# A change to a kernel

A Trainium2 kernel in Tile. Each change is traced through the code before it is run; then its result is given, and at the end why.

## The inputs

From the reference program:

~~~python
D_MODEL = 1024
BATCH = 1
SEQ = 512
DEPTH = 2
N_MIXERS = 2
ALPHA = (2 * DEPTH) ** 0.25
BETA = (8 * DEPTH) ** -0.25
LN_EPS = 1e-5
N_A = (DEPTH + 1) // 2
N_B = DEPTH // 2
D_FF = 2816
ML_HEADS = 4
ML_DQK = D_MODEL // (2 * ML_HEADS)
ML_DV = D_MODEL // ML_HEADS
ML_QK = ML_HEADS * ML_DQK
ML_PROJ = 2 * ML_QK + 2 * D_MODEL + 4 * ML_HEADS
CHUNK = 64
HEAD_DIM = 64
N_Q_HEADS = D_MODEL // HEAD_DIM
N_KV_HEADS = 4
GROUP = N_Q_HEADS // N_KV_HEADS
WINDOW = 128
BLOCK = 128
AT_PROJ = (N_Q_HEADS + 2 * N_KV_HEADS) * HEAD_DIM
MASK_VALUE = -1e30
HG_HEADS = 4
HG_DIM = 128
HG_WIDTH = HG_HEADS * HG_DIM
HG_CHUNK = 64
NSA_HEADS = 8
NSA_KV_HEADS = 2
NSA_GROUP = NSA_HEADS // NSA_KV_HEADS
NSA_DIM = 64
NSA_WIDTH = NSA_HEADS * NSA_DIM
NSA_KV_WIDTH = NSA_KV_HEADS * NSA_DIM
CMP_LEN = 32
CMP_STRIDE = 16
CMP_HIDDEN = 256
SLC_LEN = 64
SLC_TOP = 16
SLC_QBLOCK = 32
WINDOW_2 = 512
SWA_QBLOCK = 128
N_BRANCH = 3
MIX_WIDTH = HG_WIDTH + NSA_WIDTH
ROPE_THETA = 10000.0
def setup_inputs(seed=0):
    out = dict(first_inputs(seed))
    for name, value in second_inputs(seed + 1).items():
        if name != "x":
            out[name + "_2"] = value
    return out
def setup_inputs(seed=0):
    import zlib
    import numpy as np
    out = dict(_drawn_inputs(seed))
    spreads = {}
    factors = {'ml_norm_g': 8.0,
     'at_sink': 8.0,
     'hg_lb_logits_2': 8.0,
     'q_gain_2': 7.082,
     'k_gain_2': 7.718,
     'cmp_pe_k_2': 7.852}
    for name, (base, spread) in spreads.items():
        noise = np.random.default_rng([zlib.crc32(name.encode()), seed]).standard_normal(out[name].shape)
        drawn = base * np.exp(spread * noise) if base else spread * noise
        out[name] = __import__('jax').numpy.asarray(drawn.astype(out[name].dtype))
    for name, factor in factors.items():
        out[name] = (out[name] * factor).astype(out[name].dtype)
    return out
~~~

## The kernel

This version passes the check below. Parts that the changes do not touch are left out, as marked.

~~~python
from collections import deque
from contextlib import ExitStack
import numpy as np
import concourse.bass as bass
import concourse.tile as tile
from concourse import mybir
F32 = mybir.dt.float32
F32R = mybir.dt.float32r
I32 = mybir.dt.int32
AF = mybir.ActivationFunctionType
OP = mybir.AluOpType
AX = mybir.AxisListType
PSUM = bass.MemoryType.PSUM
T = 512
D = 1024
KD = 8
NM = 22
ALPHA = (2 * 2) ** 0.25
LN_EPS = 1e-5
RMS_EPS = 1e-6
HA, HB, HT = slice(0, 256), slice(256, 512), slice(0, 512)
NEG = -1e30
SLOTS = [h for p in [(i, i + 4) for i in range(4)] + [(i + 8, i + 12) for i in range(4)] for h in p]
SLOPES = [float(np.exp2(np.float32(-8.0 * (h + 1) / 16))) for h in range(16)]
CONST = {}
# ... lines 26 to 56 stand in the diff
        nc = self.nc
        c = self.const = ctx.enter_context(tc.tile_pool(name="const", bufs=1))
        self.act = ctx.enter_context(tc.tile_pool(name="act", bufs=1))
        self.wraw = ctx.enter_context(tc.tile_pool(name="wraw", bufs=3))
        self.wsp = ctx.enter_context(tc.tile_pool(name="wsp", bufs=3))
        self.tmp = ctx.enter_context(tc.tile_pool(name="tmp", bufs=2))
        self.ps = ctx.enter_context(tc.tile_pool(name="ps", bufs=8, space=PSUM))
# ... lines 64 to 66 left out
        self.ident = c.tile([128, 128], F32, name="ident")
        ones = self.tmp.tile([128, T], F32, name="sq")[:, :128]
        nc.vector.memset(ones, 1.0)
        nc.gpsimd.affine_select(self.ident, ones, pattern=[[1, 128]], compare_op=OP.is_equal, fill=0.0, base=0,
                                channel_multiplier=-1)
        self.one1 = c.tile([128, 1], F32, name="one1")
        nc.vector.memset(self.one1, 1.0)
        self.mhalf = c.tile([128, 8], F32, name="mhalf")
# ... lines 75 to 84 stand in the diff
        at, _ = CONST[name]
        return self.cc[:, at + i:at + i + n]
    def bank(self):
        return self.ps.tile([128, T], F32, name="b")
# ... lines 89 to 96 left out
        w = self.wraw.tile([128, 1024], F32, name="wr")
# ... lines 98 to 101 left out
        h = self.wsp.tile([128, 1024], F32R, name="wh")
# ... lines 103 to 107 left out
        mm(out, wh, xh, start=start, stop=False)
        mm(out, wh, xl, start=False, stop=False)
        mm(out, wl, xh, start=False, stop=stop)
    def load_x(self, xT):
        nc = self.nc
# ... lines 113 to 126 stand in the diff
        for j in jobs:
            if j[0] == "a":
                units.append((j[1], 1024))
            else:
                units.extend((s, 2 * j[2]) for s in j[1])
        ready = deque()
# ... lines 133 to 136 left out
        for j in jobs:
# ... lines 138 to 145 left out
            else:
                n = j[2]
                ps = [self.bank() for _ in range(4)]
                mm = self.nc.tensor.matmul
                for kp in range(4):
                    h, l = nxt()
                    for i in range(2):
                        k = 2 * kp + i
                        wh, wl = h[:, i * n:(i + 1) * n], l[:, i * n:(i + 1) * n]
                        for t in range(4):
                            ts = slice(t * 128, (t + 1) * 128)
                            mm(ps[t][:, :n], self.xh[k][:, ts], wh, start=k == 0, stop=False)
                            mm(ps[t][:, :n], self.xh[k][:, ts], wl, start=False, stop=False)
# ... lines 159 to 165 stand in the diff
            hl = [hp.tile([128, T], F32R, name=f"hl{m}") for m in range(NM)]
            def gate(m, pg, pu):
                sg = hp.tile([128, T], F32, name="sg", bufs=2)
                nc.scalar.activation(sg, pg, AF.Silu)
                hf = hp.tile([128, T], F32, name="hf", bufs=2)
                nc.vector.scalar_tensor_tensor(hf, pu, half, sg, op0=OP.mult, op1=OP.mult)
                self.split(hh[m], hl[m], hf)
            gate(0, *self.pre([w_in[0, :, 0], w_in[0, :, 1]]))
            pend = {}
            def cb(m, j):
                def f(p):
                    pend[j] = p
# ... lines 178 to 214 stand in the diff
        for j, a in enumerate(parts):
            for i in range(n):
# ... lines 217 to 219 left out
    def token_rows(self, v, n):
        p = self.bank()
        for i in range(n):
            self.nc.tensor.matmul(p[:, i * 128:(i + 1) * 128], v[:, i:i + 1].to_broadcast([128, 128]), self.ident,
                                  start=True, stop=True)
# ... lines 225 to 264 stand in the diff
        v = c.tmp.tile([128, 4], F32, name="lnv")
        nc.vector.tensor_mul(v[:, :n], st[:, :n], st[:, :n])
        nc.vector.tensor_sub(v[:, :n], st[:, n:2 * n], v[:, :n])
        nc.vector.tensor_scalar(v[:, :n], v[:, :n], 0.0, LN_EPS, op0=OP.max, op1=OP.add)
# ... lines 269 to 274 stand in the diff
            xs = c.x[d][:, s]
# ... lines 276 to 313 stand in the diff
            t = c.tmp.tile([128, T], F32, name="sq")
            nc.vector.scalar_tensor_tensor(t[:, :w], c.x[d][:, s], self.g[:, d:d + 1], pb[:, :w], op0=OP.mult,
                                           op1=OP.mult)
# ... lines 317 to 333 stand in the diff
    nc, tc = c.nc, c.tc
    R = 36
    with ExitStack() as ctx:
        P = ctx.enter_context(tc.tile_pool(name="ml", bufs=1))
        hh, hl = [None] * KD, [None] * KD
        qk = [P.tile([128, T], F32, name=f"qk{i}") for i in range(8)]
# ... lines 340 to 345 left out
        done = set()
        def put_qk(i):
            def f(p):
                nc.scalar.activation(qk[i], p, AF.Copy)
                done.add(f"qk{i}")
            return f
        def put_v(g):
            def f(ps):
                for t in range(4):
                    o = v[t][:, 2 * g:2 * g + 2, 0:256]
                    i = ps[t].rearrange("p (a b) -> p a b", a=2)
                    if t % 2:
                        nc.scalar.activation(o, i, AF.Copy)
                    else:
                        nc.vector.tensor_copy(o, i)
            return f
        with tc.tile_pool(name="mlg", bufs=1) as G:
# ... lines 363 to 398 left out
            nc.vector.tensor_copy(Un[32:36], UU[32:36, :, ::-1])
            nc.vector.tensor_scalar(nM[0:32], M[0:32], -1.0, None, op0=OP.mult)
# ... lines 401 to 407 stand in the diff
            for j in range(4):
                nc.tensor.transpose(pm[:, j * R:(j + 1) * R], mn[:, j * 128:(j + 1) * 128], c.ident[:R, :R])
            nc.vector.tensor_copy(UT, pu[:, :10 * R].rearrange("p (a b) -> p a b", a=10))
            nc.scalar.activation(em, pm[:, :4 * R].rearrange("p (a b) -> p a b", a=4), AF.Exp, scale=-1.0)
        W = ctx.enter_context(tc.tile_pool(name="mlw", bufs=2))
        sig = {}
        def put_o(m):
            def f(p):
                sig[m] = W.tile([128, T], F32, name="so", bufs=4)
                nc.scalar.activation(sig[m], p, AF.Sigmoid)
                done.add(f"o{m}")
# ... lines 419 to 426 stand in the diff
                    p = c.bank()
                    r = 32 * d + h
                    nc.tensor.matmul(p, c.ident[:R, r:r + 1].to_broadcast([R, 128]), nM, start=True, stop=True)
                    b = W.tile([128, T], F32, name=f"nb{d}")
# ... lines 431 to 455 left out
                for j in range(4):
# ... lines 457 to 475 left out
                    st = W.tile([128, 6], F32, name="st")
                    nc.vector.bn_stats(st, hj)
                    mv = W.tile([128, 2], F32, name="mv")
                    nc.vector.bn_aggr(mv, st)
                    rr = W.tile([128, 2], F32, name="rr")
                    nc.vector.tensor_scalar(rr[:, 1:2], mv[:, 1:2], LN_EPS, None, op0=OP.add)
                    nc.gpsimd.tensor_tensor(rr[:, 0:1], rr[:, 1:2], c.mhalf[:, 0:1], op=OP.pow)
# ... lines 483 to 489 stand in the diff
                    so = sig.pop(m)
                    nc.vector.scalar_tensor_tensor(so, pT, c.k("ml_g", m), so, op0=OP.mult, op1=OP.mult)
                    hh[m] = P.tile([128, T], F32R, name=f"mh{m}" if i else f"qk{h}")
                    hl[m] = P.tile([128, T], F32R, name=f"ml{m}" if i else f"qk{4 + h}")
                    c.split(hh[m], hl[m], so)
                    yield 0.44
        jobs = []
        for h in range(4):
# ... lines 498 to 510 stand in the diff
                if r is not None:
                    yield r
def attn(c, w_q, w_k, w_v, w_out, post):
    nc, tc = c.nc, c.tc
    with ExitStack() as ctx:
        P = ctx.enter_context(tc.tile_pool(name="at", bufs=1))
        W = ctx.enter_context(tc.tile_pool(name="atw", bufs=4))
# ... lines 518 to 527 left out
        hh = [P.tile([128, T], F32R, name=f"ah{d}") for d in range(KD)]
        hl = [P.tile([128, T], F32R, name=f"al{d}") for d in range(KD)]
        done = set()
# ... lines 531 to 535 left out
        def put_q(i):
            def f(p):
                nc.vector.tensor_scalar(qT[i], p, 0.125, None, op0=OP.mult)
                done.add(f"q{i}")
            return f
        def put_v(ps):
            for t in range(4):
                nc.scalar.activation(v[t], ps[t][:, :256], AF.Copy)
# ... lines 544 to 550 stand in the diff
            b0, b1 = max(n - 1, 0), min(n + 2, 4)
            return b0, b1 - b0, (b0 - n + 1) * 128
        def scores(it):
            i, n, hf = it
# ... lines 555 to 559 left out
            nm, sm, _ = per[i, n]
# ... lines 561 to 611 left out
        def finish(it):
            i, n, hf = it
            if not hf or n < 3:
                return
            p = c.bank()
            for j in range(4):
                nc.tensor.transpose(p[:, j * 128:(j + 1) * 128], per.pop((i, j))[2].rearrange("p a b -> p (a b)"),
                                    c.ident)
# ... lines 620 to 629 stand in the diff
        nc, tc = c.nc, c.tc
        self.c = c
        P = self.P = ctx.enter_context(tc.tile_pool(name="b2", bufs=1))
        with tc.tile_pool(name="b2t", bufs=1) as S:
# ... lines 634 to 670 left out
            self.lb = P.tile([128, 4], F32, name="lb")
# ... lines 672 to 675 left out
    def layer(self, l, w, post):
        c = self.c
        nc, tc = c.nc, c.tc
        with ExitStack() as ctx:
            P = ctx.enter_context(tc.tile_pool(name="nm", bufs=1))
            W = ctx.enter_context(tc.tile_pool(name="nw", bufs=3))
            hh, hl = [None] * KD, [None] * KD
            F = [P.tile([128, T], F32, name=f"F{h}") for h in range(4)]
            Q = [P.tile([128, T], F32, name=f"Q{h}") for h in range(4)]
            K = [P.tile([128, T], F32, name=f"K{h}") for h in range(4)]
# ... lines 686 to 691 left out
            KcT = P.tile([128, 31], F32, name="KcT")
# ... lines 693 to 702 stand in the diff
            CQ, SQ = P.tile([128, 2, 4, 64], F32, name="hv2").rearrange("p a t c -> a p t c")
            CC = P.tile([31, 64], F32, name="CC")
            SC = P.tile([31, 64], F32, name="SC")
            def table(C, S, g, co, si, shape):
# ... lines 707 to 717 left out
            done = set()
            def rope(src, C, S, scale):
                R, a, b, _ = src.shape
                n = a * b
                sq = W.tile([128, T], F32, name="rsq", bufs=1)[:R, :64 * n].rearrange("p (a b c) -> p a b c", a=a, b=b)
                nc.scalar.activation(sq, src, AF.Square)
                ss = W.tile([128, 16], F32, name="rss")[:R]
                nc.vector.tensor_reduce(ss[:, :n].rearrange("p (a b) -> p a b", a=a), sq, axis=AX.X, op=OP.add)
                nc.vector.tensor_scalar(ss[:, :n], ss[:, :n], 1.0 / 64, RMS_EPS, op0=OP.mult, op1=OP.add)
                nc.gpsimd.tensor_tensor(ss[:, 8:8 + n], ss[:, :n], c.mhalf[:R, :n], op=OP.pow)
                r = ss[:, 8:8 + n]
                if scale != 1.0:
                    nc.vector.tensor_scalar(r, r, scale, None, op0=OP.mult)
                out = W.tile([128, T], F32, name="ro", bufs=2)[:R, :64 * n]
                o = out.rearrange("p (a b c) -> p a b c", a=a, b=b)
                hb = [R, a, b, 32]
                nc.vector.tensor_mul(o, src, C[:, :, None, :].to_broadcast([R, a, b, 64]))
                nc.vector.tensor_mul(sq[..., :32], src[..., 32:], S[:, :, None, :32].to_broadcast(hb))
                nc.vector.tensor_mul(sq[..., 32:], src[..., :32], S[:, :, None, 32:].to_broadcast(hb))
                nc.vector.tensor_add(o, o, sq)
                o3 = out.rearrange("p (n c) -> p n c", c=64)
                nc.vector.tensor_mul(o3, o3, r[:, :, None].to_broadcast([R, n, 64]))
                return out
            def put_f(h):
                def f(p):
                    nc.scalar.activation(F[h], p, AF.Sigmoid)
                    if l:
                        nc.vector.tensor_scalar(F[h], F[h], self.lb1[:, h:h + 1], self.lb[:, h:h + 1], op0=OP.mult,
                                                op1=OP.add)
                    nc.vector.tensor_scalar(K[h], F[h], -1.0, 1.0, op0=OP.mult, op1=OP.add)
                return f
            def put_hq(h):
                def f(p):
                    nc.scalar.activation(Q[h], p, AF.Silu)
                return f
            def put_hi(ps):
# ... lines 754 to 777 stand in the diff
            def compress(v, X):
                ph = [c.bank() for _ in range(2)]
                for i4 in range(4):
                    w1 = c.raw(w["w1"][v, i4], 1024)
                    for ii in range(4):
                        i = 4 * i4 + ii
# ... lines 784 to 798 stand in the diff
                        src = p[64 * g:64 * g + 64]
                        for par in range(2):
                            for half in range(2):
                                tok = tokens(src, 16 * half + par)
                                nc.vector.tensor_add(
                                    X[64 * par:64 * par + 64, 8 * half:8 * half + 8, g * 31:(g + 1) * 31], tok,
                                    pe[64 * g:64 * g + 64, v, 16 * half + par:16 * half + par + 15:2, None]
                                    .to_broadcast([64, 8, 31]))
                return f
# ... lines 808 to 810 left out
            def levels(hs):
# ... lines 812 to 855 left out
                for h in hs:
                    p = c.bank()
                    for i in range(2):
                        nc.tensor.matmul(p[:, i * 256:(i + 1) * 256], K[h][:, 128 * i:128 * i + 128], Q[h][:, 256:],
                                         start=True, stop=True)
# ... lines 861 to 866 stand in the diff
                    for j, terms in enumerate((
# ... lines 868 to 875 left out
                    pv = p.rearrange("p (j v) -> p j v", j=4)
                    sq = W.tile([128, T], F32, name="rsq", bufs=1)
                    nc.scalar.activation(sq, p, AF.Square)
                    ss = W.tile([128, 16], F32, name="rss")
                    nc.vector.tensor_reduce(ss[:, :4], sq.rearrange("p (j v) -> p j v", j=4), axis=AX.X, op=OP.add)
                    nc.vector.tensor_scalar(ss[:, :4], ss[:, :4], 1.0 / 128, RMS_EPS, op0=OP.mult, op1=OP.add)
                    nc.gpsimd.tensor_tensor(ss[:, 8:12], ss[:, :4], c.mhalf[:, :4], op=OP.pow)
# ... lines 883 to 889 stand in the diff
                    nc.vector.scalar_tensor_tensor(o, pt, c.k("hg_g", l), G[h], op0=OP.mult, op1=OP.mult)
                    hh[h] = P.tile([128, T], F32R, name=f"K{h}")
                    hl[h] = P.tile([128, T], F32R, name=f"Q{h}")
                    c.split(hh[h], hl[h], o)
                    yield 0.44
            G = {}
            def put_hg(h):
                def f(p):
                    G[h] = P.tile([128, T], F32, name=f"F{h}")
                    nc.scalar.activation(G[h], p, AF.Silu)
                    done.add(f"hg{h}")
                return f
            def hgrn():
                yield from levels((0, 1))
# ... lines 904 to 910 stand in the diff
                    pv = p[:, :128].rearrange("p (i k) -> p i k", i=4)[..., :31]
                    for i in range(4):
                        nc.tensor.matmul(pv[:, i], QT[64 * g:64 * g + 64, i, ts], KcT[64 * g:64 * g + 64, :],
# ... lines 914 to 916 left out
                nc.vector.tensor_reduce(mx, ev, axis=AX.X, op=OP.max)
                nc.vector.tensor_sub(ev, ev, mx[:, :, None].to_broadcast([128, 8, 31]))
                nc.scalar.activation(ev, ev, AF.Exp)
                nc.vector.tensor_reduce(SMC[:, n].rearrange("p g i -> p (g i)"), ev, axis=AX.X, op=OP.add)
# ... lines 921 to 932 stand in the diff
                i, n, u = it
# ... lines 934 to 938 left out
                nm, sm, _ = per[i, n]
# ... lines 940 to 949 left out
            def turn(it):
                i, n, u = it
                sc = U[it]
                pt = c.bank()
# ... lines 954 to 993 left out
            def finish(it):
# ... lines 995 to 998 left out
                for j in range(4):
                    nc.tensor.transpose(p[:, j * 128:(j + 1) * 128],
                                        per.pop((i, j))[2].rearrange("p a b -> p (a b)"), c.ident)
                n = P.tile([128, 2, T], F32R, name=f"n{i}")
# ... lines 1003 to 1032 stand in the diff
        c = Core(ctx, tc, d["consts"])
        nc = tc.nc
# ... lines 1035 to 1054 stand in the diff
def _rt(a, n):
    K, N = a.shape
    return np.ascontiguousarray(a.reshape(K // 256, 2, 128, N // n, n).transpose(3, 0, 2, 1, 4)).reshape(
# ... lines 1058 to 1060 left out
def _bc(a):
    return np.broadcast_to(a.reshape(1, -1), (128, a.size))
def _rope_tables():
    half = 32
# ... lines 1065 to 1070 left out
def pack(I):
    I = {k: np.asarray(v) for k, v in I.items()}
# ... lines 1073 to 1075 left out
    def put(name, a, rows=128):
        at, n = CONST[name]
        cc[:rows, at:at + n] = a
# ... lines 1079 to 1089 left out
    put("sink", _bc(I["at_sink"][0][SLOTS]))
    put("mix_g", _vec(I["norm_mix_2"]))
    put("ffn_g", _vec(I["norm_ffn_2"]))
    put("hg_g", _vec(I["hg_gnorm_2"]))
# ... lines 1094 to 1104 stand in the diff
    put("w2", w2.transpose(3, 0, 1, 2, 4).reshape(128, 512))
    d["consts"] = cc
    def w_in(a):
# ... lines 1108 to 1110 left out
    def w_out(a):
# ... lines 1112 to 1119 left out
    d["ml_out"] = _ct(I["ml_w_out"][0])
    at = I["at_w_in"][0]
    cols = np.concatenate([np.arange(h * 64, h * 64 + 64) for h in SLOTS])
    d["at_q"], d["at_k"] = _ct(at[:, :1024][:, cols]), _ct(at[:, 1024:1280])
# ... lines 1124 to 1130 stand in the diff
        b["hf"].append(_ct(w[:, 512:1024]))
        b["hi"].append(_rt(w[:, 1024:1536], 512)[0])
        b["hg"].append(_ct(w[:, 1536:2048]))
        b["nq"].append(_rt(w[:, 2048:2560][:, heads], 512)[0])
        b["c"].append(_ct(w[:, 2560:2816]))
        ksl, vsl, ksw, vsw = (w[:, 2816 + 128 * i:2944 + 128 * i] for i in range(4))
        b["kk"].append(_rt(np.concatenate([ksl, ksw, w[:, 3328:3352]], 1), 280)[0])
        b["vv"].append(_rt(np.concatenate([vsl, vsw], 1), 256)[0])
# ... lines 1139 to 1144 stand in the diff
    return d
def kernel(**inputs):
# ... lines 1147 to 1158 left out
~~~

## The check

Each version is built for the chip and then run in the instruction-level simulator with its race detector on. The run must end, and the outputs must be finite and agree with the reference within bounds. A version can fail by a data race, a semaphore race, a deadlock, NaN or inf, wrong values, a read of memory that it has not written, or a refusal by the build. The simulator fills memory that was never written with NaN and refuses most reads of bytes that still belong to an earlier tile. Tile gives a tile its slot at its first write; tiles of one tag take their slots in the order in which the code first writes them, while other ready work may be reordered; a deadlock over slots is found when the kernel is built.

## Change 1, to the kernel above

~~~diff
--- before.py
+++ after.py
@@ -26,31 +26,11 @@
 def _lay():
     at = 0
     for name, n in (("ln_g", 48), ("ln_b", 48), ("gate_b", 1), ("ml_g", 8), ("sink", 16), ("mix_g", 16), ("ffn_g", 16),
-                    ("hg_g", 2), ("lb", 8), ("pe", 128), ("q_gain", 128), ("k_gain", 384), ("cos", 128), ("sin", 128),
-                    ("ccos", 32), ("csin", 32), ("w2", 512)):
+                    ("hg_g", 2), ("lb", 8), ("pe", 128), ("ccos", 32), ("csin", 32), ("w2", 512)):
         CONST[name] = (at, n)
         at += n
     return at
 NC_CONST = _lay()
-def streams(done, *gens):
-    st = [[g, total, 0.0, None] for g, total in gens]
-    while st:
-        ready = [s for s in st if s[3] is None or s[3] in done]
-        assert ready, [s[3] for s in st]
-        s = min(ready, key=lambda s: s[2] / s[1])
-        s[3] = None
-        try:
-            r = next(s[0])
-        except StopIteration:
-            st.remove(s)
-            continue
-        if isinstance(r, str):
-            s[3] = r
-        else:
-            s[2] += r
-def drain(g):
-    for _ in g:
-        pass
 class Core:
     def __init__(self, ctx, tc, consts):
         self.tc, self.nc = tc, tc.nc
@@ -75,10 +55,52 @@
         nc.vector.memset(self.mhalf, -0.5)
         self.onec = c.tile([128, 1], F32, name="onec")
         nc.vector.memset(self.onec, 1.0 / D)
-        self.o768 = c.tile([128, 1], F32, name="o768")
-        nc.vector.memset(self.o768, 1.0 / 768)
+        self.pivot = {}
+        for n in (4, 6):
+            self.pivot[n] = c.tile([128, 1], F32, name=f"pivot{n}")
+            nc.vector.memset(self.pivot[n], 1.0 / (128 * n))
+        self.clock, self.side = 0.0, []
         self.cc = c.tile([128, NC_CONST], F32, name="cc")
         self.consts = consts
+    def later(self, gen, tag=None):
+        self.side.append([self.clock, gen, tag])
+        self.tick(0.0)
+    def tick(self, cost):
+        self.clock += cost
+        for s in list(self.side):
+            while s in self.side and s[0] <= self.clock:
+                d = next(s[1], None)
+                if d is None:
+                    self.side.remove(s)
+                else:
+                    s[0] = self.clock + d
+    def flush(self, *tags):
+        while mine := [s for s in self.side if not tags or s[2] in tags]:
+            s = min(mine, key=lambda s: s[0])
+            if next(s[1], None) is None:
+                self.side.remove(s)
+    def run(self, *gens):
+        now = 0.0
+        st = [[g, w, 0.0, None] for g, w in gens]
+        while st:
+            ready = [s for s in st if s[3] is None or s[3]()]
+            if not ready:
+                assert self.side
+                self.flush()
+                continue
+            s = min(ready, key=lambda s: s[2])
+            if s[3] is not None:
+                s[2], s[3] = max(s[2], now), None
+                continue
+            now = max(now, s[2])
+            r = next(s[0], None)
+            if r is None:
+                st.remove(s)
+            elif callable(r):
+                s[3] = r
+            else:
+                s[2] += r / s[1]
+                self.tick(r)
     def load_consts(self):
         self.nc.sync.dma_start(self.cc, self.consts)
     def k(self, name, i=0, n=1):
@@ -113,14 +135,16 @@
         for d in range(KD):
             nc.sync.dma_start(self.x[d], xT[:, d])
             self.split(self.xh[d], self.xl[d], self.x[d], act=d % 2 == 0)
-    def pre(self, srcs, ws=None):
+    def pre(self, srcs):
         ws = [self.weights(s) for s in srcs]
         ps = [self.bank() for _ in srcs]
         for s in (HA, HB):
+            self.flush(s.start)
             for k in range(KD):
                 ks = slice(k * 128, (k + 1) * 128)
                 for (h, l), p in zip(ws, ps):
                     self.mm3(p[:, s], h[:, ks], l[:, ks], self.xh[k][:, s], self.xl[k][:, s], k == 0, k == KD - 1)
+                    self.tick(0.33)
         return ps
     def gemms(self, jobs):
         units = deque()
@@ -159,7 +183,7 @@
                             mm(ps[t][:, :n], self.xl[k][:, ts], wh, start=False, stop=k == KD - 1)
                             yield 0.65 * n / 512
                 j[3](ps)
-    def ffn(self, w_in, w_out, half, post):
+    def ffn(self, w_in, w_out, half, post, tail=2):
         nc, tc = self.nc, self.tc
         with tc.tile_pool(name="h", bufs=1) as hp:
             hh = [hp.tile([128, T], F32R, name=f"hh{m}") for m in range(NM)]
@@ -178,37 +202,38 @@
                     if j:
                         gate(m, pend[0], p)
                 return f
-            drain(self.gemms([("a", w_in[m, :, j], cb(m, j)) for m in range(1, NM) for j in range(2)]))
-            self.out_gemm(w_out, hh, hl, NM, post)
-    def out_gemm(self, w_out, hh, hl, nk, post):
+            self.run((self.gemms([("a", w_in[m, :, j], cb(m, j)) for m in range(1, NM) for j in range(2)]), 1.0))
+            self.out_gemm(w_out, hh, hl, NM, post, tail)
+    def out_gemm(self, w_out, hh, hl, nk, post, tail=2):
         nc = self.nc
         groups = [list(range(i, min(i + 8, nk))) for i in range(0, nk, 8)]
-        for h in post:
-            h.begin(self)
+        post.begin(self)
         def cols(o, d, s):
             for g in groups:
                 h, l = self.weights(w_out[d, :, g[0] * 128:(g[-1] + 1) * 128], len(g) * 128)
                 for i, k in enumerate(g):
                     ks = slice(i * 128, (i + 1) * 128)
                     self.mm3(o, h[:, ks], l[:, ks], hh[k][:, s], hl[k][:, s], k == 0, k == nk - 1)
-        def res(p, d, s):
-            nc.vector.scalar_tensor_tensor(self.x[d][:, s], self.x[d][:, s], post[0].scale, p, op0=OP.mult, op1=OP.add)
-        for d in range(6):
+                    self.tick(0.65 * (s.stop - s.start) / T)
+        head = KD - tail
+        for d in range(head):
             p = self.bank()
             cols(p, d, HT)
-            res(p, d, HT)
-            post[0].early(self, d)
-        post[0].mid(self)
-        ps = {s.start: self.bank() for s in (HA, HB)}
+            nc.vector.scalar_tensor_tensor(self.x[d], self.x[d], post.scale, p, op0=OP.mult, op1=OP.add)
+            post.early(self, d, head)
+        self.later(post.mid(self, head), "mid")
         for s in (HA, HB):
-            p = ps[s.start]
-            for i, d in enumerate((6, 7)):
-                cols(p[:, i * 256:(i + 1) * 256], d, s)
-            for i, d in enumerate((6, 7)):
-                res(p[:, i * 256:(i + 1) * 256], d, s)
-            post[0].tail(self, s)
-            for h in post[1:]:
-                h.whole(self, s)
+            ps = [self.bank() for _ in range(tail // 2)]
+            at = [(d, ps[(d - head) // 2][:, (d - head) % 2 * 256:(d - head) % 2 * 256 + 256])
+                  for d in range(head, KD)]
+            for d, o in at:
+                cols(o, d, s)
+            self.flush("mid")
+            for d, o in at:
+                post.join(self, d, s, o)
+            self.later(post.tail(self, s, head), s.start)
+        if post.final:
+            self.flush()
     def token_sums(self, parts, s):
         n = (s.stop - s.start) // 128
         p = self.bank()
@@ -225,40 +250,39 @@
         return p
 class LN:
     scale = ALPHA
-    def __init__(self, c, i):
-        self.g, self.b = c.k("ln_g", 8 * i, 8), c.k("ln_b", 8 * i, 8)
+    final = False
+    def __init__(self, c, i, then=None):
+        self.g, self.b, self.then = c.k("ln_g", 8 * i, 8), c.k("ln_b", 8 * i, 8), then
     def begin(self, c):
         self.s1 = c.lnp.tile([128, T], F32, name="lns1")
         self.s2 = c.act.tile([128, T], F32, name="lns2")
         self.pv = c.lnp.tile([128, T], F32, name="lnpv")
-    def early(self, c, d):
+        if self.then:
+            self.then.begin(c)
+    def early(self, c, d, head):
         if d == 1:
             c.nc.vector.tensor_add(self.s1, c.x[0], c.x[1])
         elif d > 1:
             c.nc.vector.tensor_add(self.s1, self.s1, c.x[d])
-    def mid(self, c):
+    def mid(self, c, head):
         nc = c.nc
+        yield 3.0
         p = c.bank()
-        nc.tensor.matmul(p, c.o768.to_broadcast([128, 128]), self.s1, start=True, stop=True)
+        nc.tensor.matmul(p, c.pivot[head].to_broadcast([128, 128]), self.s1, start=True, stop=True)
         nc.scalar.activation(self.pv, p, AF.Copy)
-        nc.vector.scalar_tensor_tensor(self.s1, self.pv, -6.0, self.s1, op0=OP.mult, op1=OP.add)
-        for d in range(6):
+        for d in range(head, KD):
+            nc.vector.scalar_tensor_tensor(c.x[d], c.x[d], ALPHA, self.pv, op0=OP.mult, op1=OP.subtract)
+        nc.vector.scalar_tensor_tensor(self.s1, self.pv, -float(head), self.s1, op0=OP.mult, op1=OP.add)
+        for d in range(head):
             nc.vector.tensor_sub(c.x[d], c.x[d], self.pv)
-            self.square(c, d, HT)
-    def square(self, c, d, s):
+            square(c, self.s2, d, HT)
+    def join(self, c, d, s, p):
+        c.nc.vector.tensor_add(c.x[d][:, s], c.x[d][:, s], p)
+        square(c, self.s2, d, s)
+        c.nc.vector.tensor_add(self.s1[:, s], self.s1[:, s], c.x[d][:, s])
+    def tail(self, c, s, head):
         nc = c.nc
-        if d == 0:
-            nc.scalar.activation(self.s2[:, s], c.x[d][:, s], AF.Square)
-        else:
-            q = c.tmp.tile([128, T], F32, name="sq")
-            nc.scalar.activation(q[:, s], c.x[d][:, s], AF.Square)
-            nc.vector.tensor_add(self.s2[:, s], self.s2[:, s], q[:, s])
-    def tail(self, c, s):
-        nc = c.nc
-        for d in (6, 7):
-            nc.vector.tensor_sub(c.x[d][:, s], c.x[d][:, s], self.pv[:, s])
-            self.square(c, d, s)
-            nc.vector.tensor_add(self.s1[:, s], self.s1[:, s], c.x[d][:, s])
+        yield 4.0
         p, n = c.token_sums([self.s1, self.s2], s)
         st = c.tmp.tile([128, 8], F32, name="lnst")
         nc.vector.tensor_copy(st[:, :2 * n], p[:, :2 * n])
@@ -269,6 +293,7 @@
         r = c.tmp.tile([128, 8], F32, name="lnr")
         nc.gpsimd.tensor_tensor(r[:, :n], v[:, :n], c.mhalf[:, :n], op=OP.pow)
         nc.vector.tensor_mul(r[:, n:2 * n], st[:, :n], r[:, :n])
+        yield 3.0
         pb = c.token_rows(r, 2 * n)
         w = n * 128
         for d in range(KD):
@@ -276,38 +301,44 @@
             nc.vector.tensor_mul(xs, xs, pb[:, :w])
             nc.vector.tensor_sub(xs, xs, pb[:, w:2 * w])
             nc.scalar.activation(xs, xs, AF.Identity, bias=self.b[:, d:d + 1], scale=self.g[:, d:d + 1])
-            if not self.last:
+            if not self.then:
                 c.split(c.xh[d][:, s], c.xl[d][:, s], xs)
-    last = False
+        if self.then:
+            for d in range(KD):
+                square(c, self.then.s2, d, s)
+            yield 12.0
+            yield from self.then.tail(c, s, head)
+def square(c, acc, d, s):
+    nc = c.nc
+    if d == 0:
+        nc.scalar.activation(acc[:, s], c.x[d][:, s], AF.Square)
+    else:
+        q = c.tmp.tile([128, T], F32, name="sq")
+        nc.scalar.activation(q[:, s], c.x[d][:, s], AF.Square)
+        nc.vector.tensor_add(acc[:, s], acc[:, s], q[:, s])
 class RMS:
     scale = 1.0
+    final = False
     def __init__(self, gain, pool=None):
         self.g, self.pool = gain, pool
     def begin(self, c):
         self.s2 = self.pool.tile([128, T], F32, name="rms2") if self.pool else c.act.tile([128, T], F32, name="lns2")
-    def early(self, c, d, s=HT):
+    def early(self, c, d, head):
+        square(c, self.s2, d, HT)
+    def mid(self, c, head):
+        yield 0.0
+    def join(self, c, d, s, p):
+        c.nc.vector.tensor_add(c.x[d][:, s], c.x[d][:, s], p)
+        square(c, self.s2, d, s)
+    def tail(self, c, s, head):
         nc = c.nc
-        if d == 0:
-            nc.scalar.activation(self.s2[:, s], c.x[d][:, s], AF.Square)
-        else:
-            q = c.tmp.tile([128, T], F32, name="sq")
-            nc.scalar.activation(q[:, s], c.x[d][:, s], AF.Square)
-            nc.vector.tensor_add(self.s2[:, s], self.s2[:, s], q[:, s])
-    def mid(self, c):
-        pass
-    def whole(self, c, s):
-        for d in range(6):
-            self.early(c, d, s)
-        self.tail(c, s)
-    def tail(self, c, s):
-        nc = c.nc
-        for d in (6, 7):
-            self.early(c, d, s)
+        yield 2.5
         p, n = c.token_sums([self.s2], s)
         v = c.tmp.tile([128, 4], F32, name="lnv")
         nc.vector.tensor_scalar(v[:, :n], p[:, :n], RMS_EPS, None, op0=OP.add)
         r = c.tmp.tile([128, 8], F32, name="lnr")
         nc.gpsimd.tensor_tensor(r[:, :n], v[:, :n], c.mhalf[:, :n], op=OP.pow)
+        yield 2.0
         pb = c.token_rows(r, n)
         w = n * 128
         for d in range(KD):
@@ -317,17 +348,20 @@
             c.split(c.xh[d][:, s], c.xl[d][:, s], t[:, :w])
 class Out:
     scale = 1.0
+    final = True
     def __init__(self, out):
         self.out = out
     def begin(self, c):
         pass
-    def early(self, c, d):
+    def early(self, c, d, head):
         c.nc.sync.dma_start(self.out[:, d], c.x[d])
-    def mid(self, c):
-        pass
-    def tail(self, c, s):
-        for d in (6, 7):
-            c.nc.sync.dma_start(self.out[:, d, s], c.x[d][:, s])
+    def mid(self, c, head):
+        yield 0.0
+    def join(self, c, d, s, p):
+        c.nc.vector.tensor_add(c.x[d][:, s], c.x[d][:, s], p)
+        c.nc.sync.dma_start(self.out[:, d, s], c.x[d][:, s])
+    def tail(self, c, s, head):
+        yield 0.0
 PAIRS = [(s, j) for j in range(4) for s in range(j + 1)]
 IDX = {p: i for i, p in enumerate(PAIRS)}
 def mlstm(c, w_gate, w_qk, w_v, w_o, w_out, post):
@@ -401,7 +435,7 @@
             nc.vector.tensor_scalar(nM[32:36], M[32:36, ::-1], -1.0, None, op0=OP.mult)
             nc.vector.tensor_copy(mn[0:32], mo[0:32])
             nc.vector.tensor_copy(mn[32:36], mo[32:36, ::-1])
-            drain(c.gemms([("a", w_qk[4], put_qk(4)), ("b", w_v[0], 512, put_v(0)), ("b", w_v[1], 512, put_v(1))]))
+            c.run((c.gemms([("a", w_qk[4], put_qk(4)), ("b", w_v[0], 512, put_v(0)), ("b", w_v[1], 512, put_v(1))]), 1.0))
             pu, pm = c.bank(), c.bank()
             for i in range(10):
                 nc.tensor.transpose(pu[:, i * R:(i + 1) * R], Un[:, i, :], c.ident[:R, :R])
@@ -419,8 +453,7 @@
             return f
         def core():
             for h in range(4):
-                yield f"qk{h}"
-                yield f"qk{4 + h}"
+                yield lambda: {f"qk{h}", f"qk{4 + h}"} <= done
                 q, k = qk[h], qk[4 + h]
                 nb = []
                 for d in range(2):
@@ -483,7 +516,7 @@
                     nc.vector.tensor_scalar(hj, hj, mv[:, 0:1], rr[:, 0:1], op0=OP.subtract, op1=OP.mult)
                 for i in range(2):
                     m = 2 * h + i
-                    yield f"o{m}"
+                    yield lambda: f"o{m}" in done
                     pT = c.bank()
                     for j in range(4):
                         nc.tensor.transpose(pT[:, j * 128:(j + 1) * 128], H[:, j, i * 128:(i + 1) * 128], c.ident)
@@ -498,13 +531,13 @@
             jobs += [("a", w_o[2 * h], put_o(2 * h)), ("a", w_o[2 * h + 1], put_o(2 * h + 1))]
             if h < 3:
                 jobs += [("a", w_qk[h + 1], put_qk(h + 1)), ("a", w_qk[h + 5], put_qk(h + 5))]
-        streams(done, (core(), 60.0), (c.gemms(jobs), 5.2 * len(jobs)))
+        c.run((core(), 60.0), (c.gemms(jobs), 5.2 * len(jobs)))
         c.out_gemm(w_out, hh, hl, KD, post)
 def pipeline(items, needs, *stages):
     n = len(items)
     for t in range(n + max(lag for _, lag in stages)):
         if t < n:
-            yield from needs(items[t])
+            yield lambda: needs(items[t])
         for f, lag in stages:
             if 0 <= t - lag < n:
                 r = f(items[t - lag])
@@ -544,7 +577,7 @@
         pre = c.pre([w_k[0], w_q[0]])
         put_k(0)(pre[0])
         put_q(0)(pre[1])
-        drain(c.gemms([("a", w_q[1], put_q(1)), ("b", w_v, 256, put_v)]))
+        c.run((c.gemms([("a", w_q[1], put_q(1)), ("b", w_v, 256, put_v)]), 1.0))
         U = {}
         per = {}
         def rng(n):
@@ -620,10 +653,10 @@
             c.split(hh[i], hl[i], p)
             return 0.44
         items = [(i, n, hf) for i in range(8) for n in range(4) for hf in range(2)]
-        core = pipeline(items, lambda it: (f"q{it[0]}", f"k{it[0] // 4}"), (scores, 0), (turn, 2), (values, 3),
+        core = pipeline(items, lambda it: {f"q{it[0]}", f"k{it[0] // 4}"} <= done, (scores, 0), (turn, 2), (values, 3),
                         (finish, 5))
         jobs = [("a", w_q[2], put_q(2)), ("a", w_k[1], put_k(1))] + [("a", w_q[i], put_q(i)) for i in range(3, 8)]
-        streams(done, (core, 75.0), (c.gemms(jobs), 5.2 * len(jobs)))
+        c.run((core, 75.0), (c.gemms(jobs), 5.2 * len(jobs)))
         c.out_gemm(w_out, hh, hl, KD, post)
 class Block2:
     def __init__(self, ctx, c):
@@ -693,10 +726,11 @@
             vcd = P.tile([128, 2, 64], F32, name="vcd")
             w2 = c.k("w2", 0, 512).rearrange("p (l v m n) -> p l v m n", l=2, v=2, m=2)[:, l]
             pe = c.k("pe", 0, 128).rearrange("p (l v n) -> p l v n", l=2, v=2)[:, l]
-            cos = c.k("cos", 0, 128).rearrange("p (t n) -> p t n", t=4)
-            sin = c.k("sin", 0, 128).rearrange("p (t n) -> p t n", t=4)
-            qg = c.k("q_gain", 64 * l, 64)
-            kg = c.k("k_gain", 192 * l, 192).rearrange("p (b n) -> p b n", b=3)
+            rt = P.tile([128, T], F32, name="hv3")
+            nc.sync.dma_start(rt, w["rope"])
+            cos, sin = (rt[:, 128 * i:128 * i + 128].rearrange("p (t n) -> p t n", t=4) for i in range(2))
+            qg = rt[:, 256:320]
+            kg = rt[:, 320:].rearrange("p (b n) -> p b n", b=3)
             HV = []
             CK = P.tile([128, 4, 2, 64], F32, name="hv0")
             SK = P.tile([128, 4, 2, 64], F32, name="hv1")
@@ -754,24 +788,29 @@
                 for t in range(4):
                     HV.append(P.tile([128, 4, 128], F32, name=f"hv{t}"))
                     nc.scalar.activation(HV[t], ps[t].rearrange("p (a b) -> p a b", a=4), AF.Copy)
+                done.add("hi")
             def put_kk(ps):
                 for t in range(4):
                     nc.vector.tensor_copy(GT[:, t], ps[t][:, 256:280])
                     o = rope(ps[t][:, :256].rearrange("p (a b c) -> p a b c", a=2, b=2), CK[:, t], SK[:, t], 1.0)
+                    yield 3.5
                     pt = c.bank()
                     for b in range(2):
                         nc.tensor.transpose(pt[:, b * 128:(b + 1) * 128], o[:, b * 128:(b + 1) * 128], c.ident)
                     nc.scalar.activation(KT[:, :, t * 128:(t + 1) * 128],
                                          pt[:, :256].rearrange("p (a b) -> p a b", a=2), AF.Copy)
                 nc.scalar.activation(GT, GT, AF.Sigmoid)
+                done.add("k")
             def put_nq(ps):
                 for t in range(4):
                     o = rope(ps[t].rearrange("p (a b c) -> p a b c", a=1, b=8), CQ[:, t:t + 1], SQ[:, t:t + 1], 0.125)
+                    yield 5.0
                     pt = c.bank()
                     for b in range(4):
                         nc.tensor.transpose(pt[:, b * 128:(b + 1) * 128], o[:, b * 128:(b + 1) * 128], c.ident)
                     nc.scalar.activation(QT[:, :, t * 128:(t + 1) * 128], pt.rearrange("p (a b) -> p a b", a=4),
                                          AF.Copy)
+                done.add("q")
             def put_vv(ps):
                 for t in range(4):
                     nc.scalar.activation(V[t], ps[t][:, :256].rearrange("p (a b c) -> p a b c", a=2, b=2), AF.Copy)
@@ -784,15 +823,29 @@
                         for m in range(2):
                             o = ii * 256 + m * 128
                             nc.tensor.matmul(ph[m][:, :62], w1[:, o:o + 128], X[:, i], start=i == 0, stop=i == 15)
+                        yield 0.22
+                c.later(compressed(v, ph))
+            def compressed(v, ph):
                 hid = W.tile([128, 2, 62], F32, name="hid", bufs=1)
                 for m in range(2):
                     nc.scalar.activation(hid[:, m], ph[m][:, :62], AF.Silu)
+                yield 2.0
                 po = c.bank()
                 for g in range(2):
                     for m in range(2):
                         nc.tensor.matmul(po[:31, g * 64:(g + 1) * 64], hid[:, m, g * 31:(g + 1) * 31], w2[:, v, m],
                                          start=m == 0, stop=m == 1)
-                return po
+                if v:
+                    for i in range(4):
+                        nc.scalar.activation(vcd[32 * i:32 * i + 31],
+                                             po[:31, :128].rearrange("p (g c) -> p g c", g=2), AF.Copy)
+                else:
+                    o = rope(po[:31, :128].rearrange("p (a b c) -> p a b c", a=1, b=2), CC[:, None], SC[:, None], 1.0)
+                    yield 3.0
+                    pt = c.bank()
+                    nc.tensor.transpose(pt[:, :31], o, c.ident[:31, :31])
+                    nc.vector.tensor_copy(KcT, pt[:, :31])
+                done.add(f"c{v}")
             def put_c(v, X):
                 def f(p):
                     for g in range(2):
@@ -861,6 +914,7 @@
                     X2[h] = W.tile([128, T], F32, name="X2", bufs=2)
                     nc.scalar.activation(X2[h], p, AF.Copy)
                     yield 0.86
+                yield lambda: "hi" in done
                 for h in hs:
                     A, B, E = AT.pop(h), X1.pop(h), X2.pop(h)
                     p = c.bank()
@@ -883,7 +937,7 @@
                     o = W.tile([128, T], F32, name="ro", bufs=2)
                     nc.vector.tensor_mul(o.rearrange("p (j v) -> p j v", j=4), pv,
                                          ss[:, 8:12, None].to_broadcast([128, 4, 128]))
-                    yield f"hg{h}"
+                    yield lambda: f"hg{h}" in done
                     pt = c.bank()
                     for j in range(4):
                         nc.tensor.transpose(pt[:, j * 128:(j + 1) * 128], o[:, j * 128:(j + 1) * 128], c.ident)
@@ -904,7 +958,7 @@
                 yield from levels((2, 3))
             def cmp_scores(n):
                 ts = slice(n * 128, (n + 1) * 128)
-                e = W.tile([128, 8, 32], F32, name="ce", bufs=1)
+                e = W.tile([128, 8, 32], F32, name="ce", bufs=2)
                 ev = e[:, :, :31]
                 for g in range(2):
                     p = c.bank()
@@ -921,12 +975,13 @@
                 if n == 0:
                     nc.vector.tensor_mul(ev, ev, self.cm1[:, None, :].to_broadcast([128, 8, 31]))
                 nc.vector.memset(e[:, :, 31:32], 0.0)
+                yield 4.0
                 pt = c.bank()
                 for g in range(2):
                     nc.tensor.transpose(pt[:, g * 128:(g + 1) * 128],
                                         e[:, 4 * g:4 * g + 4].rearrange("p a b -> p (a b)"), c.ident)
                 nc.vector.tensor_copy(PcT[:, n], pt[:, :256].rearrange("p (g t) -> p g t", g=2))
-                return 1.1
+                done.add(f"p{n}")
             U = {}
             per = {}
             def scores(it):
@@ -1003,30 +1058,25 @@
                 hh[4 + i], hl[4 + i] = n[:, 0], n[:, 1]
                 c.split(hh[4 + i], hl[4 + i], p)
                 return 0.44
-            for h, p in enumerate(c.pre([w["hf"][0], w["hf"][1]])):
+            for h, p in enumerate(c.pre([w["hf"][h] for h in range(4)])):
                 put_f(h)(p)
             X = [P.tile([128, 16, 62], F32, name=f"n{v}") for v in range(2)]
-            drain(c.gemms([("a", w["c"][0], put_c(0, X[0])), ("a", w["c"][1], put_c(1, X[1])),
-                           ("b", w["kk"], 280, put_kk), ("b", w["nq"], 512, put_nq)]))
-            po = compress(0, X[0])
-            o = rope(po[:31, :128].rearrange("p (a b c) -> p a b c", a=1, b=2), CC[:, None], SC[:, None], 1.0)
-            pv = compress(1, X[1])
-            for i in range(4):
-                nc.scalar.activation(vcd[32 * i:32 * i + 31], pv[:31, :128].rearrange("p (g c) -> p g c", g=2),
-                                     AF.Copy)
-            pt = c.bank()
-            nc.tensor.transpose(pt[:, :31], o, c.ident[:31, :31])
-            nc.vector.tensor_copy(KcT, pt[:, :31])
-            drain(c.gemms([("a", w["hf"][2], put_f(2)), ("a", w["hf"][3], put_f(3))]
-                          + [("a", w["hq"][h], put_hq(h)) for h in range(4)]
-                          + [("b", w["vv"], 256, put_vv), ("b", w["hi"], 512, put_hi)]))
+            c.run((c.gemms([("a", w["c"][0], put_c(0, X[0])), ("a", w["c"][1], put_c(1, X[1])),
+                            ("b", w["kk"], 280, lambda ps: c.later(put_kk(ps)))]), 1.0))
+            c.run((compress(0, X[0]), 1.0))
+            c.run((compress(1, X[1]), 1.0))
+            c.run((c.gemms([("a", w["hq"][0], put_hq(0)), ("b", w["nq"], 512, lambda ps: c.later(put_nq(ps)))]
+                           + [("a", w["hq"][h], put_hq(h)) for h in range(1, 4)] + [("b", w["vv"], 256, put_vv)]), 1.0))
             items = [(i, n, u) for i in range(4) for n in range(4) for u in range(4)]
             def nsa():
+                yield lambda: {"hi"} <= done
+                c.flush()
                 for n in range(4):
-                    yield cmp_scores(n)
-                yield from pipeline(items, lambda it: (), (scores, 0), (turn, 2), (values, 3), (finish, 5))
-            jobs = [("a", w["hg"][h], put_hg(h)) for h in range(4)]
-            streams(done, (nsa(), 75.0), (hgrn(), 40.0), (c.gemms(jobs), 5.2 * len(jobs)))
+                    c.later(cmp_scores(n))
+                    yield 0.6
+                yield from pipeline(items, lambda it: f"p{it[1]}" in done, (scores, 0), (turn, 2), (values, 3), (finish, 5))
+            jobs = [("b", w["hi"], 512, put_hi)] + [("a", w["hg"][h], put_hg(h)) for h in range(4)]
+            c.run((c.gemms(jobs), 60.0), (nsa(), 110.0), (hgrn(), 50.0))
             c.out_gemm(w["out"], hh, hl, KD, post)
 def program(tc, d, out):
     with ExitStack() as ctx:
@@ -1035,20 +1085,17 @@
         c.load_x(d["xT"])
         c.load_consts()
         with tc.tile_pool(name="lnp", bufs=1) as c.lnp:
-            c.ffn(d["w_in"][0], d["w_out"][0], 0.5, [LN(c, 0)])
-            mlstm(c, d["ml_gate"], d["ml_qk"], d["ml_v"], d["ml_o"], d["ml_out"], [LN(c, 1)])
-            c.ffn(d["w_in"][1], d["w_out"][1], 0.5, [LN(c, 2)])
-            c.ffn(d["w_in"][2], d["w_out"][2], 0.5, [LN(c, 3)])
-            attn(c, d["at_q"], d["at_k"], d["at_v"], d["at_out"], [LN(c, 4)])
-            ln = LN(c, 5)
-            ln.last = True
-            c.ffn(d["w_in"][3], d["w_out"][3], 0.5, [ln, RMS(c.k("mix_g", 0, 8), c.lnp)])
+            c.ffn(d["w_in"][0], d["w_out"][0], 0.5, LN(c, 0))
+            mlstm(c, d["ml_gate"], d["ml_qk"], d["ml_v"], d["ml_o"], d["ml_out"], LN(c, 1))
+            c.ffn(d["w_in"][1], d["w_out"][1], 0.5, LN(c, 2))
+            c.ffn(d["w_in"][2], d["w_out"][2], 0.5, LN(c, 3))
+            attn(c, d["at_q"], d["at_k"], d["at_v"], d["at_out"], LN(c, 4))
+            c.ffn(d["w_in"][3], d["w_out"][3], 0.5, LN(c, 5, RMS(c.k("mix_g", 0, 8), c.lnp)), 4)
         b2 = Block2(ctx, c)
         for l in range(2):
-            w = {n: d["b_" + n][l] for n in ("hf", "hq", "hg", "c", "hi", "nq", "kk", "vv", "w1", "out")}
-            b2.layer(l, w, [RMS(c.k("ffn_g", 8 * l, 8))])
-            post = [RMS(c.k("mix_g", 8, 8))] if l == 0 else [Out(out)]
-            c.ffn(d["b_win"][l], d["b_wout"][l], 1.0, post)
+            w = {n: d["b_" + n][l] for n in ("hf", "hq", "hg", "c", "hi", "nq", "kk", "vv", "w1", "out", "rope")}
+            b2.layer(l, w, RMS(c.k("ffn_g", 8 * l, 8)))
+            c.ffn(d["b_win"][l], d["b_wout"][l], 1.0, Out(out) if l else RMS(c.k("mix_g", 8, 8)))
 def _ct(a, n=128):
     K, N = a.shape
     return np.ascontiguousarray(a.reshape(K // 128, 128, N // n, n).transpose(2, 1, 0, 3)).reshape(N // n, 128, -1)
@@ -1094,11 +1141,7 @@
     put("lb", _vec(I["hg_lb_logits_2"]))
     pe = np.stack([I["cmp_pe_k_2"], I["cmp_pe_v_2"]], 1).transpose(3, 0, 1, 2).reshape(64, 128)
     put("pe", np.concatenate([pe, pe], 0))
-    put("q_gain", _bc(I["q_gain_2"]))
-    put("k_gain", _bc(I["k_gain_2"]))
     co, si, cco, csi = _rope_tables()
-    put("cos", co.reshape(4, 128, 32).transpose(1, 0, 2).reshape(128, 128))
-    put("sin", si.reshape(4, 128, 32).transpose(1, 0, 2).reshape(128, 128))
     put("ccos", cco, 31)
     put("csin", csi, 31)
     w2 = np.stack([I["cmp_w2_k_2"], I["cmp_w2_v_2"]], 1).reshape(2, 2, 2, 128, 64)
@@ -1124,7 +1167,7 @@
     d["at_v"] = _rt(at[:, 1280:], 256)[0]
     d["at_out"] = _ct(I["at_w_out"][0][cols])
     heads = np.concatenate([np.arange(h * 64, h * 64 + 64) for i in range(4) for h in (i, i + 4)])
-    b = {n: [] for n in ("hf", "hq", "hg", "c", "hi", "nq", "kk", "vv", "w1", "out")}
+    b = {n: [] for n in ("hf", "hq", "hg", "c", "hi", "nq", "kk", "vv", "w1", "out", "rope")}
     for l in range(2):
         w = I["w_in_2"][l]
         b["hq"].append(_ct(w[:, :512]))
@@ -1139,6 +1182,8 @@
         w1 = np.stack([I["cmp_w1_k_2"][l], I["cmp_w1_v_2"][l]])
         b["w1"].append(np.ascontiguousarray(w1.reshape(2, 4, 4, 128, 256).transpose(0, 1, 3, 2, 4)).reshape(
             2, 4, 128, 1024))
+        b["rope"].append(np.concatenate([a.reshape(4, 128, 32).transpose(1, 0, 2).reshape(128, 128) for a in (co, si)]
+                                        + [_bc(I["q_gain_2"][l]), _bc(I["k_gain_2"][l])], 1))
         b["out"].append(_ct(I["w_out_2"][l][np.concatenate([np.arange(512), 512 + heads])]))
     for n, a in b.items():
         d["b_" + n] = np.stack(a)
~~~

### Trace

**Step 1. Hunks in order.**
- `_lay`: drops q_gain, k_gain, cos and sin (768 columns). `streams` and `drain` go.
- Core: `pivot[4]`, `pivot[6]` replace `o768`; `later`, `tick`, `flush`, `run` are added.
- `pre`: flushes tag `s.start` before each half, ticks 0.33 per `mm3`.
- `out_gemm`: one post object, `tail` 2 or 4, `mid` and `tail` become deferred generators.
- LN, RMS, Out: generators with yields; `join`; LN chains `then`.
- mLSTM, attention, `pipeline`: string waits become lambdas.
- Block 2 layer: `rt` on tag "hv3"; kk, nq, compress and cmp_scores deferred; "ce" gets bufs=2; `c.pre` goes from two `hf` sources to four; `hi` moves into the last run.
- Program and packing: new post objects, a "rope" input.

**Step 2. Driver.** `run` removes a generator when `next(s[0], None)` is None, so a yielded None would drop work. The printed yields are floats or lambdas, and `pipeline` guards with `if r is not None`. The lambdas read `h`, `m`, `t` late, but the generator is suspended there, so the values are current. No printed side generator calls `tick` or `flush`, so none is re-entered. This closes.

**Step 3. LN arithmetic.** For head 6, `s1` sums x[0..5]; `pivot[6]` = 1/768, so `pv` is the mean over 768 features. Tail tiles become `ALPHA*x - pv`, `s1` loses 6·pv, and `join` adds the product and accumulates. Head 4 uses 1/512 and 4·pv. `self.flush("mid")` stands before `join`, so scaling precedes the addition. The algebra is the old one.

**Step 4. What is pending when ffn 3 ends?** It has `LN(c, 5, RMS(..., c.lnp))` and tail=4. The HA tail is queued before HB's columns. Those tick 4·22·0.325 = 28.6, more than 4+3+12+2.5+2 = 23.5, so HA finishes. HB is queued last: `later` runs it only to `yield 4.0`. `final` is False, so no flush follows. HB's reads of `s1`, `s2` and `rms2` are therefore emitted after the `lnp` pool has closed. Whether the builder tolerates that by making later tiles wait for those accesses, the Trainium skill does not say; it stays a separate risk.

**Step 5. Tag "hv3".** `rt` is [128, 512] fp32, the same 2 KiB as HV[3]. Its views feed the table building; CK/SK serve kk and CQ/SQ serve nq. nq's generator needs 4·5.0 = 20 ticks; if an "a" job ticks 5.2 as the weighting `5.2 * len(jobs)` suggests, three hq jobs give 15.6, then vv gives 32·0.325 = 10.4, and hi 20.8 before `put_hi` writes. CQ's last read precedes the new hv2. This closes on that estimate; the "a" loop itself is left out.

**Step 6. Deferred kk and compress.** `hid` has bufs=1. compressed(0) writes it, then reads it 2.0 later; compress(1) takes 16·0.22 = 3.52 before compressed(1) writes it again. "ro" has two slots: kk0, kk1 at 3.5, cmp0 near 5.5, kk2 at 7.0 (kk1 just transposed), kk3 at 10.5 (cmp0 transposed near 8.5). At most two are live. Banks at that time number about six of eight. No clash.

**Step 7. The four-source `pre`.** The call is `c.pre([w["hf"][h] for h in range(4)])`. It does `ws = [self.weights(s) for s in srcs]`, and each `weights` makes `h = self.wsp.tile([128, 1024], F32R, name="wh")`. The pool is `tc.tile_pool(name="wsp", bufs=3)`, with no override on that tile. Are four `wh` tiles live together?
- The loop runs `for s in (HA, HB)`, `for k in range(KD)`, then over all four weights. wh0 is read at (HA, k=0) and last at (HB, k=7).
- wh0, wh1, wh2 take the three slots. wh3's first write must take a slot released by one of them, and the earliest release follows that tile's HB matmuls.

Four tiles, three slots: the excess is real.

**Step 8. Can reordering rescue it?** Matmuls of wh0, wh1, wh2 write other banks than ps[3], so they could run ahead of wh3's. With all of xh ready, wh0 could finish HA and HB, be released, and wh3 would follow. The question is thus whether HB's operand can be ready first.

**Step 9. Where HB's xh comes from.** `self.xh[k][:, HB]` is written by the HB tail, still pending from step 4. Its next piece calls `token_sums`, which takes `p = self.bank()`, tag "b", then two `token_rows` banks and another sums bank.
- Code order: `pre` makes its banks and calls `flush(0)`, which does not touch tag 256. At HA, k=0 the four `mm3` write ps[0], ps[1], ps[2], ps[3], ticking 0.33 each, total 1.32.
- The tail is due 4.0 after it was queued. No tick or flush is printed between; Block2's construction has left-out lines, but the printed ones hold neither. 13 ticks of 0.33 make 4.29, so `token_sums` is emitted at k=3, after ps[3] was written in code.
- In any case `flush(256)` comes only after HA.

So ps[3] precedes the tail's bank among first writes of tag "b".

**Step 10. The circle.** Tiles of one tag are first written in code order, so:
1. the `token_sums` bank waits for ps[3]'s first write;
2. that write needs wh3;
3. wh3 needs a slot from wh0, wh1 or wh2;
4. each is released only after its HB matmuls;
5. these need xh HB;
6. xh HB needs the HB tail, hence the `token_sums` bank.

Free banks do not help, since the order within the tag blocks. Reordering does not help either, since every link is a data or slot dependency or the order within the tag.

**Step 11. Is it new, and does it recur?** The old call had two sources, so two `wh` of three. The other printed calls, `self.pre([w_in[0, :, 0], w_in[0, :, 1]])` and `c.pre([w_k[0], w_q[0]])`, also have two; those pending HB tails meet no slot shortage. Layer 1 repeats the circle after the layer 0 ffn's RMS tail.

**Step 12. Remaining places.** "ce" with bufs=2 for four deferred cmp_scores: each is emitted 0.6 apart with `e` held for 4.0, so several `e` are live. The third `e` is first written in code at about 1.2 in nsa time, before the first is transposed. The other streams' ticks also advance the clock, and the first `e`'s transpose does not need the third's, except through tag "b" order: the third call's score banks precede the first's `pt`, but those need no `e` slot for the matmul, only for evacuation. It could tighten there too; it comes later than step 10.

**Step 13. Weighing.** The circle of step 10 holds on every schedule and would be found at build, in the slot allocation. The closed `lnp` pool of step 4 is only possible as a separate refusal or stale read. The forecast is a deadlock over slots: four `wh` against three, closed through the HB tail's PSUM bank.

Verdict before the run: it deadlocks (chance of passing: 4 in 100).

### Result

The version deadlocked.

~~~text
DeadlockException: Deadlock detected!
Tile wh_15555 (needed by I-15557, InstActivation from kernel.py::114) is waiting for a slot of tag 'wh' (without tag= or offset=, a tile's tag is its name) of pool 'wsp' (bufs=3); all of that tag's slots are held by wh_15537, wh_15543, wh_15549.
Tile wr_15917 (needed by I-15918, InstDMACopy from kernel.py::120) is waiting for a slot of tag 'wr' (without tag= or offset=, a tile's tag is its name) of pool 'wraw' (bufs=3); all of that tag's slots are held by wr_15553, wr_15872, wr_15878.
If the tiles on a line above must be live at the same time, raise bufs= for their tag or give some of them another tag.
  line 1199, in kernel: with tile.TileContext(nc) as tc:
~~~

## Trying a fix

Steps 7 and 10 found this: wh_15555 is the fourth `wh` of Block 2's `c.pre`, while wh_15537, wh_15543 and wh_15549 hold the three `wsp` slots until their HB matmuls. wr_15553 likely holds the fourth raw weight. A repair must keep at most three open.

~~~diff
--- before.py
+++ after.py
@@ -1059,6 +1059,7 @@
                 c.split(hh[4 + i], hl[4 + i], p)
                 return 0.44
-            for h, p in enumerate(c.pre([w["hf"][h] for h in range(4)])):
-                put_f(h)(p)
+            for a in (0, 2):
+                for h, p in enumerate(c.pre([w["hf"][a], w["hf"][a + 1]]), a):
+                    put_f(h)(p)
             X = [P.tile([128, 16, 62], F32, name=f"n{v}") for v in range(2)]
             c.run((c.gemms([("a", w["c"][0], put_c(0, X[0])), ("a", w["c"][1], put_c(1, X[1])),
~~~

Each call now holds two `wh` tiles against three slots, so all HA matmuls can run, the HB tail gets its bank, and the slots free. Both layers use this line. No memory is added, unlike a fourth buffer. What remains is the use of `lnp` tiles after their pool closes, the two `ce` slots for four deferred scores, and the estimated order on `hv2`. The message names none of these, so passing is more likely than not. Chance of passing: 69 in 100.

The patched version passed the check.

The run confirms that two `wh` tiles per call fit the three slots; the bank order of step 10 was not tested alone, and the patched version was not run on a chip. The patch cures the fault for the check. It gives up part of the wider `pre`: 16 ticks of 0.33 instead of 32 now stand before `flush(256)`. The other printed `pre` calls already have two sources. The sentence before the patch that a repair must keep at most three `wh` tiles open was too strict: a fourth slot in `wsp`, where SBUF has room for it, would also remove the shortage, as the message itself proposes. That repair was not run.

## Why change 1 failed

The deciding rule, that tiles of one tag are first written in code order, comes from the stated behaviour of the check; the slot count comes from code and message. The message names no bank, so the closing link through tag "b" is likely rather than shown. Before the change the layer's `pre` had two sources, so its matmuls over HA needed no slot that only the HB tail could free.

On a chip. The build stops while the instructions are being ordered, so no program exists and nothing reaches a chip.

The trace in hindsight. Steps 7, 9 and 10 decided it and hold; the bank link of step 10 is not named in the message and stays likely. The recounts hold: 88 · 0.325 = 28.6 against 23.5, and with four sources the 13th tick of 0.33 (4.29) falls at k=3. Step 4 names `s2` beside the tiles of the closed pool, though LN takes `s2` from `c.act`. Step 5 rested on an estimate for the left-out "a" loop, and step 6's bank count is a rough guess. Both open doubts, the closed `lnp` pool of step 4 and the "ce" slots of step 12, stand unchanged in the patched version, whose pass settles them for this check.

To carry over. When a call that keeps all its weight tiles live across two passes gains sources, count them against the tag's bufs, and check whether the second pass needs work that must wait behind the extra source, here through a tag that both use and whose first writes follow code order.
